# A change to a kernel

A Trainium2 kernel in raw Bass. Each change is traced through the code before it is run; then its result is given, and at the end why.

## The inputs

From the reference program:

~~~python
D_MODEL = 1024
BATCH = 1
SEQ = 256
DEPTH = 2
GRID_W = 64
CTX_LEN = 256
NORM_EPS = 1e-6
RW_HEAD_DIM = 64
RW_DIM = D_MODEL // 2
RW_HEADS = RW_DIM // RW_HEAD_DIM
RW_LORA_W = 32
RW_LORA_A = 32
RW_LORA_G = 96
RW_GN_EPS = 64e-5
RW_COLS = 3 * RW_DIM + 2 * RW_LORA_W + 2 * RW_LORA_A + RW_LORA_G
RW_SPLITS = (RW_DIM, 2 * RW_DIM, 3 * RW_DIM, 3 * RW_DIM + 2 * RW_LORA_W, 3 * RW_DIM + 2 * RW_LORA_W + 2 * RW_LORA_A)
MB_HEAD_DIM = 64
MB_DIM = D_MODEL // 2
MB_HEADS = MB_DIM // MB_HEAD_DIM
MB_GROUPS = 2
MB_STATE = 128
MB_CONV = 5
MB_CHUNK = 128
MB_XBC = MB_DIM + 2 * MB_GROUPS * MB_STATE
MB_COLS = MB_DIM + MB_XBC + 2 * MB_HEADS
MB_SPLITS = (MB_DIM, MB_DIM + MB_XBC)
MIX_IN = RW_COLS + MB_COLS
MIX_OUT = RW_DIM + MB_DIM
NA_HEAD_DIM = 64
NA_HEADS = D_MODEL // NA_HEAD_DIM
NA_KH = 8
NA_KW = 16
NA_QB = 16
NA_KB = 32
D_FF = 2816
N_EXPERTS = 8
TOP_K = 2
CONV_WIDTH = 3
D_CONV = 512
N_DIFF_HEADS = 4
DIFF_QK_DIM = 64
DIFF_V_DIM = 128
N_FOURIER_GROUPS = 8
def setup_inputs(seed=0):
    out = dict(first_inputs(seed))
    for name, value in second_inputs(seed + 1).items():
        if name != "x":
            out[name + "_2"] = value
    return out
def setup_inputs(seed=0):
    import zlib
    import numpy as np
    out = dict(_drawn_inputs(seed))
    spreads = {}
    factors = {'rw_w_up': 5.039,
     'rw_k_k': 2.896,
     'rw_k_a': 2.956,
     'rw_gn_w': 5.097,
     'rw_gn_b': 19.76,
     'mb_conv_b': 4.258,
     'mb_d': 4.603,
     'mb_norm_w': 2.811,
     'na_rpb': 27.257,
     'moe_router_b': 17.977,
     'ctx_2': 3.707,
     'ada_b_2': 5.807,
     'lambda_qk_2': 8.0,
     'subln_g_2': 8.0}
    for name, (base, spread) in spreads.items():
        noise = np.random.default_rng([zlib.crc32(name.encode()), seed]).standard_normal(out[name].shape)
        drawn = base * np.exp(spread * noise) if base else spread * noise
        out[name] = jnp.asarray(drawn.astype(out[name].dtype))
    for name, factor in factors.items():
        out[name] = (out[name] * factor).astype(out[name].dtype)
    return out
~~~

## The kernel

This version passes the check below. Parts that the changes do not touch are left out, as marked.

~~~python
import math
from contextlib import ExitStack
import numpy as np
import concourse.bass as bass
from concourse import mybir
F32 = mybir.dt.float32
ALU = mybir.AluOpType
ACT = mybir.ActivationFunctionType
AX = mybir.AxisListType
P = 128
D = 1024
KT = D // P
TC = 256
TL = 256
T = TC + TL
NCH = T // P
CTX, LAT = slice(0, TC), slice(TC, T)
SEQS = (CTX, LAT)
# ... lines 19 to 171 left out
    def did(self, engine, *names):
        self.count[engine] = self.count.get(engine, 0) + 1
        for name in names:
            assert (engine, name) not in self.values, (engine, name)
            self.values[engine, name] = self.count[engine]
        return 1
    def at(self, engine, name):
        return 1 if self.known is None else self.known[engine, name]
# ... lines 180 to 186 left out
def build(nc, w, out, counts, stop="end"):
    did, at, now = counts.did, counts.at, counts.now
    PE, AC, VE = "tensor", "scalar", "vector"
    PEM, ACM, VEM = "tensor, experts", "scalar, experts", "vector, experts"
    slots, first = plan_slots(w)
    with ExitStack() as ctx:
# ... lines 193 to 216 left out
        arena = sb("arena", 15872)
# ... lines 218 to 232 left out
        pe_done, act_done, vec_done = sem("pe_done"), sem("act_done"), sem("vec_done")
# ... lines 234 to 241 left out
        UNITS = [(d, step if d == 0 else step ^ 1, pg)
# ... lines 243 to 267 left out
        v_, k_, r_ = cut(arena, 2048, 4, T), cut(arena, 4160, 4, T), cut(mix_t, 2048, 4, T)
# ... lines 269 to 272 left out
        kk = cut(arena, 11328, 4, T)
# ... lines 274 to 295 left out
        ar = [take(m, 2, 256) for m in ("ym", "ring 2")]
# ... lines 297 to 345 left out
        which, w_pick, info = cut(small, 444, EXTRA, 16), cut(small, 524, EXTRA, 16), small[:, 604:620]
# ... lines 347 to 493 left out
        def _(pe):
# ... lines 495 to 598 left out
            for c in range(NCH):
                cs_ = slice(c * P, c * P + P)
                if c >= 2:
                    pe.wait_ge(vec_done, at(VE, ("bt", c - 2)))
                turned(("xt", c), lambda m: xb[:, m, cs_], 2 + c % 2)
                turned(("bt", c), lambda m: xb[:, 4 + m, cs_], 4 + c % 2, 2)
            for g in range(2):
                for c in range(NCH):
                    cs_ = slice(c * P, c * P + P)
                    i = mm(bank[g][:, c * P:c * P + P], xb[:, 4 + g, cs_], xb[:, 6 + g, cs_],
# ... lines 609 to 619 left out
            for d in range(2):
                for step in range(NCH):
                    c = step if d == 0 else step ^ 1
                    cs_ = slice(c * P, c * P + P)
# ... lines 624 to 639 left out
                    if u == 6:
                        pe.wait_ge(vec_done, at(VE, ("mods", 1)))
                        pe.wait_ge(act_done, at(AC, ("kk sq", 3)))
# ... lines 643 to 645 left out
                        i.then_inc(pe_done, did(PE, "kk sums"))
                    if u:
                        pe.wait_ge(vec_done, at(VE, ("unit", u - 1)))
                    if step:
                        for g in range(2):
                            i = mm(bank[3][:, 256 * g:256 * g + 256], xb[:, 6 + g, cs_],
# ... lines 652 to 655 left out
                    for h in range(8):
                        i = mm(bank[2][:, h * HD:h * HD + HD], mt[:, h, :],
                               xdt[:, c, h * HD:h * HD + HD], start=True, stop=True,
                               skip_group_check=True)
                    i.then_inc(pe_done, did(PE, ("y diag", u)))
                    pe.wait_ge(vec_done, at(VE, ("xd2", u)))
                    for g in range(2):
                        i = mm(bank[4][:, 256 * g:256 * g + 256], bt[:, c, g * P:g * P + P],
                               xd2[:, 256 * g:256 * g + 256], start=True, stop=True,
                               skip_group_check=True)
                    i.then_inc(pe_done, did(PE, ("states", u)))
                    u += 1
            pe.wait_ge(vec_done, at(VE, "kk var"))
            ada_turned(2)
            pe.wait_ge(vec_done, at(VE, ("shift", 8)))
            rkv_tile(9)
            pe.wait_ge(vec_done, at(VE, "kk rstd"))
            for j in range(4):
                mm(bank[j], const("heads")[32 * j:32 * j + 32, :], kk_var[32 * j:32 * j + 32, :],
                   start=True, stop=True).then_inc(pe_done, did(PE, ("kk", j)))
            rkv_tile(10)
            pe.wait_ge(vec_done, at(VE, ("mods", 2)))
            rkv_tile(11)
            def upwards(n):
                if n:
                    pe.wait_ge(vec_done, at(VE, ("w0", 1, n - 1)))
                    pe.wait_ge(act_done, at(AC, ("ic", 1, n - 1)))
                else:
                    pe.wait_ge(up_in, 4 * 16)
                    pe.wait_ge(act_done, at(AC, "tanh"))
                    pe.wait_ge(vec_done, at(VE, ("kk", 3)))
                ns = slice(n * P, n * P + P)
                for d in range(2):
                    ws, as_ = slice(32 * d, 32 * d + 32), slice(64 + 32 * d, 96 + 32 * d)
                    mm(bank[d], llw[ws, ns], upw[ws, :], start=True, stop=True
                       ).then_inc(pe_done, did(PE, ("w", d, n)))
                    mm(bank[2 + d], upw[as_, ns], llw[as_, :], start=True, stop=True
                       ).then_inc(pe_done, did(PE, ("ic", d, n)))
            upwards(0)
            rkv_tile(12)
            upwards(1)
            pe.wait_ge(vec_done, at(VE, ("shift", 9)))
            rkv_tile(13)
            upwards(2)
            upwards(3)
            pe.wait_ge(vec_done, at(VE, "ym end"))
            pe.wait_ge(vec_done, at(VE, ("shift", 12)))
            pe.wait_ge(vec_done, at(VE, ("w0", 1, 3)))
            for j in range(4):
                turned(("ym turned", j), lambda m: ym[:, m, j * P:j * P + P], LATE_BANKS[0][j])
            pe.wait_ge(act_done, at(AC, ("ic", 1, 3)))
            pe.wait_ge(vec_done, at(VE, ("shift", 13)))
            for c in range(NCH):
                turned(("vt", c), lambda m: v_[:, m, c * P:c * P + P], LATE_BANKS[1][c])
            pe.wait_ge(act_done, at(AC, "lg"))
            for j in range(4):
                pe.wait_ge(act_done, at(AC, ("norm ym", j)))
                mm(bank[LATE_BANKS[0][j]], gup[0:96, j * P:j * P + P], llg[0:96, :], start=True, stop=True
                   ).then_inc(pe_done, did(PE, ("gate", j)))
            for j in range(4):
                pe.wait_ge(act_done, at(AC, ("vt", j)))
                pe.wait_ge(vec_done, at(VE, ("rk", j)))
                mm(bank[LATE_BANKS[1][j]], const("head"), kdka[:, j, :], start=True, stop=True
                   ).then_inc(pe_done, did(PE, ("rk", j)))
            def decays(u):
                d, c, pg = UNITS[u]
                if u == 0:
                    pe.wait_ge(vec_done, at(VE, "bonus"))
                    pe.wait_ge(act_done, at(AC, ("gate", 3)))
                    pe.wait_ge(act_done, at(AC, ("sig", 1, 3)))
                for jj in range(2):
                    j = 2 * pg + jj
                    mm(bank[jj][:, 0:258], sig[d][:, c, j * P:j * P + P],
                       const("decay_f" if d == 0 else "decay_b", 258), start=True, stop=True
                       ).then_inc(pe_done, did(PE, ("decays", u, jj)))
            def by_token(u):
                pe.wait_ge(vec_done, at(VE, ("kh", u)))
                for m in range(4):
                    i = nc.tensor.transpose(bank[5][:, m * P:m * P + P],
                                            (bh if m < 2 else kh)[:, m % 2, :], ident)
# ... lines 736 to 741 stand in the diff
                            hp = slice(64 * q, 64 * q + 64)
                            i = mm(bank[banks[q]][:, 256 * jj:256 * jj + 256], src[hp, jj, :],
                                   ar[u % 2][hp, jj, :], start=True, stop=True, skip_group_check=True)
                i.then_inc(pe_done, did(PE, ("grams", u)))
            def grams_a(u):
                pe.wait_ge(vec_done, at(VE, ("bb", u, 1)))
                for jj in range(2):
                    for q in range(2):
                        hp = slice(64 * q, 64 * q + 64)
                        i = mm(bank[(6, 1)[q]][:, P * jj:P * jj + P], ar[u % 2][hp, jj, 0:P],
                               bh[hp, jj, :], start=True, stop=True, skip_group_check=True)
                i.then_inc(pe_done, did(PE, ("A", u)))
            def two(b, o, lhs, rhs):
                for m in range(2):
                    i = mm(bank[b][:, o + P * m:o + P * m + P], lhs[:, m, :], rhs[:, m, :],
                           start=True, stop=True, skip_group_check=True)
                return i
            def squared(name, u, p, i):
                two(POWER_BANK[p], 0, half_of(ED, i, p, 1), half_of(ED, i, p, 0)
                    ).then_inc(pe_done, did(PE, (name, u, p)))
            def grown(name, u, p, by, i, halves=(0,)):
                t_ = half_of(TD, i, p, 0)
                for half in halves:
                    ins = two(GROW_BANK[p], 256 * half, *((t_, by) if half else (by, t_)))
                ins.then_inc(pe_done, did(PE, (name, u, p)))
            def squares(u):
                pe.wait_ge(vec_done, at(VE, ("D0", u)))
                for p in range(2):
                    squared("E2", u, p, 0)
            def bridge(u, lv, p):
                if p == 0:
                    pe.wait_ge(vec_done, at(VE, ("bm", u, lv)))
                pe.wait_ge(vec_done, at(VE, (("T8 turned", u, p), ("Tm turned", u, 0, p), ("Tm", u, 1, p))[lv]))
                two(POWER_BANK[p], 0, bm[lv][:, 2 * p:2 * p + 2, :], half_of(TD, 1 - lv % 2, p, 1)
                    ).then_inc(pe_done, did(PE, ("Z", u, lv, p)))
            def merged(u, lv, p):
                pe.wait_ge(act_done, at(AC, ("Z", u, lv, p)))
                z = zt[:, 2 * p:2 * p + 2, :]
                grown(("Tm", lv), u, p, z, 1 - lv % 2, ((0,), (0, 1), (1,))[lv])
            decays(0)
            by_token(0)
            grams(0)
            grams_a(0)
            squares(0)
            for u, (d, c, pg) in enumerate(UNITS):
                last = u + 1 == len(UNITS)
                if not last:
                    decays(u + 1)
                pe.wait_ge(vec_done, at(VE, ("T1", u)))
                for p in range(2):
                    pe.wait_ge(act_done, at(AC, ("E2", u, p)))
                    grown("T2", u, p, half_of(ED, 1, p, 0), 0)
                    pe.wait_ge(vec_done, at(VE, ("E2 turned", u, p)))
                    squared("E4", u, p, 1)
                for p in range(2):
                    pe.wait_ge(act_done, at(AC, ("E4", u, p)))
                    pe.wait_ge(vec_done, at(VE, ("T2", u, p)))
                    grown("T4", u, p, half_of(ED, 0, p, 0), 1)
                    pe.wait_ge(vec_done, at(VE, ("E4 turned", u, p)))
                    squared("E8", u, p, 0)
                if not last:
                    by_token(u + 1)
                for p in range(2):
                    pe.wait_ge(act_done, at(AC, ("E8", u, p)))
                    pe.wait_ge(vec_done, at(VE, ("T4", u, p)))
                    grown("T8", u, p, half_of(ED, 1, p, 0), 0)
                if not last:
                    grams(u + 1)
                for p in range(2):
                    bridge(u, 0, p)
                for p in range(2):
                    merged(u, 0, p)
                pe.wait_ge(vec_done, at(VE, ("sin", u)))
                if not last:
                    pe.wait_ge(vec_done, at(VE, ("kb", u + 1, 0)))
                for jj in range(2):
                    mm(bank[0][:, P * jj:P * jj + P], ar[u % 2][:, jj, 0:P],
                       sin_[u % 2][:, jj, :], start=True, stop=False,
                       skip_group_check=True)
                    for q in range(2):
# ... lines 822 to 831 left out
                if not last:
# ... lines 833 to 837 left out
                if not last:
                    pe.wait_ge(vec_done, at(VE, ("kb", u + 1, 1)))
                for jj in range(2):
                    mm(bank[5][:, P * jj:P * jj + P], ar[u % 2][:, jj, P:2 * P],
# ... lines 842 to 856 left out
                if not last:
# ... lines 858 to 1154 left out
            outputs_back().then_inc(pe_done, did(PE, "back last"))
# ... lines 1156 to 1284 left out
            for g in range(KT):
                if g >= 2:
                    pe.wait_ge(act_done, at(AC, ("fm", g - 2)))
                for c in range(2):
                    for part in range(2):
                        i = mm(bank[4 + g % 2][:, 0:TL], fab[:, c, g, part * P:part * P + P],
                               dft[part][:, c, :], start=(c + part == 0), stop=(c + part == 2))
# ... lines 1292 to 1296 left out
        def _(ac):
# ... lines 1298 to 1370 left out
            def own(n):
# ... lines 1372 to 1376 left out
                else:
                    dst = llw if j == 12 else (r_, k_, v_)[j // 4][:, j % 4, :]
# ... lines 1379 to 1384 left out
            for u in range(8):
# ... lines 1386 to 1390 left out
                if 2 <= u < 6:
                    ac.wait_ge(vec_done, at(VE, ("shift", u)))
                    act(kk_sq[u - 2], k_[:, u - 2, :], ACT.Square, scale=col("rw_k_k", u - 2)
                        ).then_inc(act_done, did(AC, ("kk sq", u - 2)))
# ... lines 1395 to 1398 left out
            ac.wait_ge(vec_done, at(VE, "kk var"))
            act(kk_var, kk_var, ACT.Sqrt).then_inc(act_done, did(AC, "kk root"))
# ... lines 1401 to 1452 left out
            def bridge_out(u, lv):
                for p in range(2):
                    ac.wait_ge(pe_done, at(PE, ("Z", u, lv, p)))
                    copy(("Z", u, lv, p), zt[:, 2 * p:2 * p + 2, :], cut(bank[POWER_BANK[p]], 0, 2, P))
# ... lines 1457 to 1459 left out
            for u in range(len(UNITS)):
                last = u + 1 == len(UNITS)
                if not last:
# ... lines 1463 to 1465 left out
                if not last:
# ... lines 1467 to 1474 left out
                if not last:
# ... lines 1476 to 1482 left out
            def first_parts(ns):
                for n in ns:
# ... lines 1485 to 1487 left out
                    for s in range(2):
                        copy(("first part", n, s), sums[n % SUMS][:, s, :], chunk[2 * n % CHUNKS][:, 0, :],
# ... lines 1490 to 1647 left out
        def _(ve):
# ... lines 1649 to 1681 left out
            def residual(name, j, src, gate, seqs):
                for s in seqs:
                    part = src[:, SEQS[s]] if len(seqs) == 2 else src
                    V.scalar_tensor_tensor(hT[:, j, SEQS[s]], part, mod(*gate, j, s), hT[:, j, SEQS[s]],
# ... lines 1686 to 1711 left out
            def products_by_partition(ns):
                for n in ns:
                    b = LATER[n // ADA][0]
                    for k in range(KT):
# ... lines 1716 to 1718 left out
                        for s in range(2 if k else 0):
                            dst, cond = sums[n % SUMS][:, s, :], csil[:, b, k, s:s + 1]
                            if k == 1:
                                ve.wait_ge(act_done, at(AC, ("first part", n, s)))
# ... lines 1723 to 1725 left out
                            ins.then_inc(vec_done, did(VE, ("chunk", i) if k % 4 == 3 and s
                                                       else ("later part", n, k, s)))
            def columns_out(g):
# ... lines 1729 to 1733 left out
                for c in range(4):
# ... lines 1735 to 1740 left out
                    V.tensor_tensor(dst, src, add.rearrange("p (m t) -> p m t", t=4), ALU.add
                                    ).then_inc(vec_done, did(VE, ("later", of) if c == 3 else ("later part", of, c)))
# ... lines 1743 to 1753 left out
            def shift(n):
# ... lines 1755 to 1758 left out
                else:
                    rows_, prev, next_ = slice(0, P), col("mu_prev", j), col("mu_next", j)
                    dst = llw if j == 12 else (r_, k_, v_)[j // 4][:, j % 4, :]
# ... lines 1762 to 1771 left out
            for j in range(8):
# ... lines 1773 to 1776 left out
                for tap in range(1, 5):
                    name = ("conv", j) if tap == 4 else ("conv part", j, tap)
# ... lines 1779 to 1805 left out
            for d in range(2):
# ... lines 1807 to 1810 left out
                for step in range(NCH):
                    c = step if d == 0 else step ^ 1
                    last = P - 1 if d == 0 else 0
# ... lines 1814 to 1821 left out
                    for half in range(2):
                        tot = cut(bank[half], 0, 4, P)[:, :, last]
                        V.tensor_tensor(dcs[:, 4 * half:4 * half + 4], tot,
                                        cs[:, c, d, 4 * half:4 * half + 4], ALU.subtract
                                        ).then_inc(vec_done, did(VE, ("dcs part", u, half)))
# ... lines 1827 to 1837 left out
                    if u == 7:
                        ve.wait_ge(pe_done, at(PE, "kk sums"))
                        op("kk var", V.tensor_scalar(kk_var, bank[6], 1e-24, None, ALU.max))
# ... lines 1841 to 1844 left out
                    else:
                        op(("y", u), V.tensor_tensor(ym[:, c, :], ym[:, c, :], bank[2], ALU.add))
                    if step:
                        if step == 1 and d == 0:
                            ve.wait_ge(act_done, at(AC, "ecs"))
                        op(("off", u), V.tensor_tensor(
                            cut(dec_t, 0, 8, HD), cut(bank[3], 0, 8, HD),
                            wide(ecs[:, c, d, :][:, :, None], 8, HD), ALU.mult))
                        op(("y2", u), V.tensor_tensor(ym[:, c, :], ym[:, c, :], dec_t[:, 0:512], ALU.add))
                        op(("st", u), V.tensor_tensor(cut(st_m, 0, 8, HD), cut(st_m, 0, 8, HD),
                                                      wide(etot[:, :, None], 8, HD), ALU.mult))
                        ve.wait_ge(pe_done, at(PE, ("states", u)))
                        op(("unit", u), V.tensor_tensor(st_m, st_m, bank[4], ALU.add))
                    else:
                        ve.wait_ge(pe_done, at(PE, ("states", u)))
                        op(("unit", u), V.tensor_copy(st_m, bank[4]))
                    u += 1
            ve.wait_ge(act_done, at(AC, "kk root"))
            op("kk rstd", V.reciprocal(kk_var, kk_var))
            ada_out(2)
            scales([1])
            tmp = cut(mix_t, 0, NCH, RW)
            for c in range(NCH):
                op(("dx", c), V.tensor_tensor(cut(tmp[:, c, :], 0, 8, HD), cut(xt[:, c, :], 0, 8, HD),
                                              wide(row("mb_d", 8)[:, :, None], 8, HD), ALU.mult))
            op("ym 1", V.tensor_tensor(ym, ym, tmp, ALU.add))
            op("ym 2", V.tensor_tensor(ym, ym, zg, ALU.mult))
            shift(9)
            for j in range(4):
                ve.wait_ge(pe_done, at(PE, ("kk", j)))
                op(("kk", j), V.scalar_tensor_tensor(kk[:, j, :], k_[:, j, :], col("rw_k_k", j), bank[j],
                                                     ALU.mult, ALU.mult))
            op("ym sq", V.tensor_tensor(tmp, ym, ym, ALU.mult))
            op("ym ss", V.tensor_reduce(small[:, 416:424], cut(mix_t, 0, 8, 256), AX.X, ALU.add))
            op("ss_m", V.tensor_scalar(small[:, 416:424], small[:, 416:424], 1.0 / 256, RMS_EPS,
                                       ALU.mult, ALU.add))
            shift(10)
            def w0(n):
                for d in range(2):
                    ve.wait_ge(pe_done, at(PE, ("w", d, n)))
                    V.tensor_tensor(sig[d][:, n, :], bank[d], w0row[:, RW * d:RW * d + RW], ALU.add
                                    ).then_inc(vec_done, did(VE, ("w0", d, n)))
            def keyed(j):
                for d in range(2):
                    ve.wait_ge(act_done, at(AC, ("kd 0", d, j)))
                    V.tensor_tensor(kd[d][:, j, :], kd[d][:, j, :], k_[:, j, :], ALU.mult
                                    ).then_inc(vec_done, did(VE, ("kd", d, j)))
                    V.tensor_tensor(ic[d][:, j, :], ic[d][:, j, :], kk[:, j, :], ALU.mult
                                    ).then_inc(vec_done, did(VE, ("b", d, j)))
            def keys_by_query(j):
                ve.wait_ge(vec_done, at(VE, ("b", 1, j)))
                op(("rk 0", j), V.tensor_scalar(kdka[:, j, :], kd[0][:, j, :], col("rw_r_k", j), None, ALU.mult))
                op(("rk 1", j), V.scalar_tensor_tensor(kdka[:, j, :], kd[1][:, j, :], col("rw_r_k", 4 + j),
                                                       kdka[:, j, :], ALU.mult, ALU.add))
                op(("rk", j), V.tensor_tensor(kdka[:, j, :], kdka[:, j, :], r_[:, j, :], ALU.mult))
            w0(0)
            shift(11)
            ve.wait_ge(act_done, at(AC, "rs_m"))
            op("rs_m", V.reciprocal(small[:, 416:424], small[:, 424:432]))
            flat = ym.rearrange("p c (g n) -> p (c g) n", g=2)
            V.tensor_tensor(flat, flat, wide(small[:, 416:424][:, :, None], 8, 256), ALU.mult
                            ).then_inc(vec_done, did(VE, "ym end"))
            w0(1)
            shift(12)
            keyed(0)
            w0(2)
            keyed(1)
            shift(13)
            w0(3)
            keyed(2)
            keyed(3)
            for j in range(4):
                keys_by_query(j)
            for j in range(4):
                ve.wait_ge(pe_done, at(PE, ("rk", j)))
                V.tensor_tensor(bonus[:, j, :], bank[LATE_BANKS[1][j]], v_[:, j, :], ALU.mult
                                ).then_inc(vec_done, did(VE, "bonus" if j == 3 else ("bonus", j)))
            op("state 0", V.memset(state, 0.0))
            def decayed(u, part):
                d, c, pg = UNITS[u]
# ... lines 1925 to 1940 stand in the diff
                                        ).then_inc(vec_done, did(VE, ("sin", u) if jj else ("sin 0", u)))
            def masked(u, q):
                m_t = const("lower" if UNITS[u][0] else "upper", 256)
                ve.wait_ge(pe_done, at(PE, ("grams", u)))
                for name, b, dst in (("bb", (6, 1)[q], bb), ("kb", (0, 5)[q], kb)):
                    V.tensor_tensor(dst[u % 2][:, 2 * q:2 * q + 2, :], cut(bank[b], 0, 2, 256),
                                    wide(m_t[:, None, :], 2, 256), ALU.mult
                                    ).then_inc(vec_done, did(VE, (name, u, q)))
            def masked_a(u, q):
                m_a = const("upper" if UNITS[u][0] else "lower")
                ve.wait_ge(pe_done, at(PE, ("A", u)))
                V.tensor_tensor(dm[u % 2][:, 2 * q:2 * q + 2, :], cut(bank[(6, 1)[q]], 0, 2, P),
                                wide(m_a[:, None, :], 2, P), ALU.mult
                                ).then_inc(vec_done, did(VE, ("dm", u, q)))
            diag = wide(const("diag16")[:, None, None, :], 2, 2, P)
            eye = wide(ident[:, None, None, :], 2, 2, P)
            def whole(t, i, half):
                return t[i].rearrange("p q (f m n) -> p q f m n", f=2, m=2)[:, :, half]
            def heads(t):
                return t.rearrange("p (q m) n -> p q m n", q=2)
            def diagonal(u, part):
                if part == 0:
                    ve.wait_ge(vec_done, at(VE, ("bb", u, 1)))
                    V.tensor_tensor(whole(ED, 0, 0), heads(bb[u % 2][:, :, 0:P]), diag, ALU.mult
                                    ).then_inc(vec_done, did(VE, ("E0", u)))
                if part == 1:
                    ve.wait_ge(vec_done, at(VE, ("dm", u, 1)))
                    op(("D0", u), V.tensor_tensor(whole(ED, 0, 1), heads(dm[u % 2]), diag, ALU.mult))
                    V.tensor_tensor(whole(TD, 0, 0), whole(ED, 0, 1), eye, ALU.add
                                    ).then_inc(vec_done, did(VE, ("T1", u)))
            def power_turned(name, u, p, i):
                ve.wait_ge(act_done, at(AC, (name, u, p)))
                V.transpose(ED[i][:, p, 256:512], ED[i][:, p, 0:256]
                            ).then_inc(vec_done, did(VE, (name + " turned", u, p)))
            def grown(name, u, p, i, before):
                ve.wait_ge(vec_done, before)
                ve.wait_ge(pe_done, at(PE, (name, u, p)))
                V.tensor_tensor(TD[1 - i][:, p, 0:256], TD[i][:, p, 0:256], bank[GROW_BANK[p]][:, 0:256], ALU.add
                                ).then_inc(vec_done, did(VE, (name, u, p)))
            def inverse_turned(name, u, p, i, before):
                ve.wait_ge(vec_done, before)
                V.transpose(TD[i][:, p, 256:512], TD[i][:, p, 0:256]).then_inc(vec_done, did(VE, name))
            def merged(u, lv, p, before):
                ve.wait_ge(vec_done, before)
                ve.wait_ge(pe_done, at(PE, (("Tm", lv), u, p)))
                o, e = ((0, 256), (0, 512), (256, 512))[lv]
                i = 1 - lv % 2
                V.tensor_tensor(TD[1 - i][:, p, o:e], TD[i][:, p, o:e], bank[GROW_BANK[p]][:, o:e], ALU.add
                                ).then_inc(vec_done, did(VE, ("Tm", u, lv, p)))
# ... lines 1990 to 1996 stand in the diff
            for q in range(2):
                masked_a(0, q)
            diagonal(0, 0)
# ... lines 2000 to 2030 stand in the diff
                    merged(u, 1, p, at(VE, ("Tm turned", u, 0, p)))
                if not last:
                    for q in range(2):
                        masked_a(u + 1, q)
                    diagonal(u + 1, 0)
                for p in range(2):
# ... lines 2037 to 2042 stand in the diff
                op(("s sum", u), V.tensor_tensor(stt_, sin_[u % 2], cut(bank[6], 0, 2, P), ALU.add))
                for jj in range(2):
                    V.scalar_tensor_tensor(state[:, 4 * d + 2 * pg + jj, :], stt_[:, jj, :],
                                           ex[u % 2][:, jj, 257:258], const("head"), ALU.mult, ALU.mult
                                           ).then_inc(vec_done, did(VE, ("state 1" if jj else "state 0", u)))
                ve.wait_ge(pe_done, at(PE, ("y", u)))
                y_ = yt[:, c, 256 * pg:256 * pg + 256]
                if d == 0:
                    V.tensor_copy(y_, bank[5][:, 0:256]).then_inc(vec_done, did(VE, ("state", u)))
# ... lines 2052 to 2057 stand in the diff
            m_, v_h, rt_ = small[:, 32:64], small[:, 64:96], small[:, 96:128]
            op("yr sum", V.tensor_reduce(m_, yh, AX.X, ALU.add))
            op("yr mean", V.tensor_scalar(m_, m_, 1.0 / HD, None, ALU.mult))
            op("yr centre", V.tensor_tensor(yh, yh, wide(m_[:, :, None], 32, HD), ALU.subtract))
            op("yr sq", V.tensor_tensor(sq, yh, yh, ALU.mult))
            op("yr ss", V.tensor_reduce(v_h, sq, AX.X, ALU.add))
            op("yr var", V.tensor_scalar(v_h, v_h, 1.0 / HD, GN_EPS, ALU.mult, ALU.add))
            ve.wait_ge(act_done, at(AC, "yr root"))
            op("yr rstd", V.reciprocal(m_, rt_))
            op("yr norm", V.tensor_tensor(yh, yh, wide(m_[:, :, None], 32, HD), ALU.mult))
            for j in range(4):
                ve.wait_ge(act_done, at(AC, ("gn", j)))
                op(("gn bonus", j), V.tensor_tensor(mix[:, j, :], mix[:, j, :], bonus[:, j, :], ALU.add))
                V.tensor_tensor(mix[:, j, :], mix[:, j, :], gate[:, j, :], ALU.mult
                                ).then_inc(vec_done, did(VE, "o_rw" if j == 3 else ("o_rw", j)))
            ve.wait_ge(again_in, 2 * 16)
            for j in range(KT):
                ve.wait_ge(pe_done, at(PE, ("mix out", j)))
                residual("mix res", j, bank[MIX_BANKS[j % 5]], (0, 0, 2), (0, 1))
                if j >= 4:
                    products_by_partition(EARLY_PAIRS[j - 4])
            norm(1, slice(0, T))
            products_by_partition(pairs_of(1))
            for j in range(FT):
                ve.wait_ge(act_done, at(AC, ("sg", j)))
                ve.wait_ge(pe_done, at(PE, ("ffn3", "tile", j)))
                V.tensor_tensor(G[:, j, :], sg[j % 2], bank[2 * (j % 2) + 1], ALU.mult
                                ).then_inc(vec_done, did(VE, ("gu", j)))
                if j:
                    columns_out(j - 1)
                products_by_partition(pairs_of(j + 2))
            for n in range(KT):
                if n + 1 < KT:
                    products_by_partition(pairs_of(FT + n + 2))
                ve.wait_ge(pe_done, at(PE, ("ffn out", n)))
                residual("ffn res", n, bank[2 + n % 4], (0, 0, 5), (0, 1))
                columns_out(FT + n - 1)
            columns_out(FT + KT - 1)
            norm(2, slice(0, T))
            columns_out(FT + KT)
            ve.wait_ge(bias_in, 16)
            flat = rb.rearrange("p h (r k) -> p (h r) k", k=GRID_W)
            op("rb 0", V.tensor_tensor(flat, flat, wide(const("win", 64)[:, None, :], 96, 64), ALU.mult))
            op("rb", V.tensor_tensor(flat, flat, wide(const("out_win", 64)[:, None, :], 96, 64), ALU.add))
            def maxima(u):
                j, qt = NA_UNITS[u]
                i0 = (2 - 2 * qt) * GRID_W
                ve.wait_ge(pe_done, at(PE, ("s1", u)))
                for q in range(2):
                    s_lat = bank[2 * (u % 2) + q][:, LAT]
                    V.tensor_tensor(s_lat, s_lat, rb[:, 2 * j + q, i0:i0 + TL], ALU.add
                                    ).then_inc(vec_done, did(VE, ("s lat", u, q)))
                ve.wait_ge(vec_done, now(VE))
                for q in range(2):
                    V.tensor_reduce(negmax[:, u, q:q + 1], bank[2 * (u % 2) + q], AX.X, ALU.max,
                                    negate=True).then_inc(vec_done, did(VE, ("m1", u, q)))
            def output(u):
                j, qt = NA_UNITS[u]
                ve.wait_ge(pe_done, at(PE, ("o1", u)))
                V.tensor_tensor(cut(otok[:, qt, :], j * P, 2, HD), cut(bank[6], 128 * (u % 2), 2, HD),
                                wide(rsum[:, u, :][:, :, None], 2, HD), ALU.mult
                                ).then_inc(vec_done, did(VE, ("otok", u)))
            def output_turned(u):
                j, qt = NA_UNITS[u]
                ve.wait_ge(pe_done, at(PE, ("o1 turned", u)))
                V.tensor_copy(o1[:, j, qt * P:qt * P + P], bank[7][:, P * (u % 4):P * (u % 4) + P]
                              ).then_inc(vec_done, did(VE, ("o1", u)))
            n_units = len(NA_UNITS)
            maxima(0)
            for u in range(n_units):
                if u + 1 < n_units:
                    maxima(u + 1)
                ve.wait_ge(act_done, at(AC, ("exp1", u, 1)))
                op(("r1", u), V.reciprocal(rsum[:, u, :], esum[:, u, :]))
                if u >= 1:
                    output(u - 1)
                if u >= 2:
                    output_turned(u - 2)
            output(n_units - 1)
            output_turned(n_units - 2)
# ... lines 2138 to 2181 left out
            for i in range(2):
                op(("order part", i), V.tensor_tensor(cmp_[:, i], cut(const("first", 64), 0, NE, NE),
# ... lines 2184 to 2189 left out
                op(("which", i), V.scalar_tensor_tensor(which[:, i, :], order, float(i), over,
                                                        ALU.is_equal, ALU.mult))
# ... lines 2192 to 2265 left out
            ve.wait_ge(pe_done, at(PE, "back last"))
# ... lines 2267 to 2406 left out
~~~

## The check

Each version is built for the chip and then run in the instruction-level simulator with its race detector on. The run must end, and the outputs must be finite and agree with the reference within bounds. A version can fail by a data race, a semaphore race, a deadlock, NaN or inf, wrong values, a read of memory that it has not written, or a refusal by the build. The simulator fills memory that was never written with NaN and refuses most reads of bytes that still belong to an earlier tile. The race detector takes semaphore waits and drains, with what follows from them, as order. Queue order serves between TensorE's matmuls and transposes, except in the row-tile case below; on another engine it does not order a compute instruction's write after an earlier compute instruction's read, whatever the distance. It also counts as data races, when nothing orders them, two engines on one PSUM bank and 32-partition quadrant, reads included; two matmuls from different row tiles of one tiling mode into one bank and quadrant; and two Pool instructions in which different Q7 cores both read or both write the same 16 partitions, the cores being counted from each operand's start partition. A wait on an engine's compute instruction covers its earlier compute instructions. Most reads of SBUF or PSUM bytes last written under another tensor's name are refused, padding included.

## Change 1, to the kernel above

~~~diff
--- before.py
+++ after.py
@@ -736,6 +736,7 @@
                 i.then_inc(pe_done, did(PE, ("bkt", u)))
             def grams(u):
                 pe.wait_ge(act_done, at(AC, ("bkt", u)))
+                pe.wait_ge(vec_done, at(VE, ("ar r", u)))
                 for jj in range(2):
                     for banks, src in (((6, 1), bh), ((0, 5), kh)):
                         for q in range(2):
@@ -1925,16 +1926,18 @@
                 js, cs_, e = slice(2 * pg, 2 * pg + 2), slice(c * P, c * P + P), ex[u % 2]
                 if part == 0:
                     ve.wait_ge(act_done, at(AC, ("ei", u, 1)))
-                    V.scalar_tensor_tensor(ar[u % 2][:, :, 0:P], kk[:, js, cs_], -1.0, e[:, :, P:2 * P],
-                                           ALU.mult, ALU.mult).then_inc(vec_done, did(VE, ("ar a", u)))
-                    V.tensor_tensor(ar[u % 2][:, :, P:2 * P], r_[:, js, cs_], e[:, :, 0:P], ALU.mult
-                                    ).then_inc(vec_done, did(VE, ("ar r", u)))
-                if part == 1:
                     V.tensor_tensor(bh, ic[d][:, js, cs_], ei, ALU.mult
                                     ).then_inc(vec_done, did(VE, ("bh", u)))
+                if part == 1:
                     V.tensor_tensor(kh, kd[d][:, js, cs_], ei, ALU.mult
                                     ).then_inc(vec_done, did(VE, ("kh", u)))
                 if part == 2:
+                    V.scalar_tensor_tensor(ar[u % 2][:, :, 0:P], kk[:, js, cs_], -1.0, e[:, :, P:2 * P],
+                                           ALU.mult, ALU.mult).then_inc(vec_done, did(VE, ("ar a", u)))
+                if part == 3:
+                    V.tensor_tensor(ar[u % 2][:, :, P:2 * P], r_[:, js, cs_], e[:, :, 0:P], ALU.mult
+                                    ).then_inc(vec_done, did(VE, ("ar r", u)))
+                if part == 4:
                     for jj in range(2):
                         V.tensor_scalar(sin_[u % 2][:, jj, :], state[:, 4 * d + 2 * pg + jj, :],
                                         e[:, jj, 256:257], None, ALU.mult
@@ -1990,7 +1993,7 @@
             def bridge_mask(u, lv):
                 off = wide(const(("off32", "off64", "off128")[lv])[:, None, :], 4, P)
                 V.tensor_tensor(bm[lv], dm[u % 2], off, ALU.mult).then_inc(vec_done, did(VE, ("bm", u, lv)))
-            for part in range(3):
+            for part in range(5):
                 decayed(0, part)
             for q in range(2):
                 masked(0, q)
@@ -2000,31 +2003,34 @@
             diagonal(0, 1)
             for p in range(2):
                 power_turned("E2", 0, p, 1)
+            for lv in range(3):
+                bridge_mask(0, lv)
             for u, (d, c, pg) in enumerate(UNITS):
                 last = u + 1 == len(UNITS)
                 grown("T2", u, 0, 0, at(VE, ("T1", u)))
                 if not last:
                     decayed(u + 1, 0)
                 power_turned("E4", u, 0, 0)
+                if not last:
+                    decayed(u + 1, 1)
                 grown("T2", u, 1, 0, at(VE, ("T1", u)))
                 power_turned("E4", u, 1, 0)
                 grown("T4", u, 0, 1, at(VE, ("T2", u, 0)))
                 if not last:
-                    decayed(u + 1, 1)
+                    decayed(u + 1, 2)
                 grown("T4", u, 1, 1, at(VE, ("T2", u, 1)))
-                bridge_mask(u, 0)
                 for p in range(2):
                     grown("T8", u, p, 0, at(VE, ("T4", u, p)))
+                    if not last and p == 0:
+                        decayed(u + 1, 3)
                     inverse_turned(("T8 turned", u, p), u, p, 1, at(VE, ("T8", u, p)))
                 if not last:
-                    decayed(u + 1, 2)
-                bridge_mask(u, 1)
+                    decayed(u + 1, 4)
                 if not last:
                     masked(u + 1, 0)
                 for p in range(2):
                     merged(u, 0, p, at(VE, ("T8", u, p)))
                     inverse_turned(("Tm turned", u, 0, p), u, p, 0, at(VE, ("Tm", u, 0, p)))
-                bridge_mask(u, 2)
                 if not last:
                     masked(u + 1, 1)
                 for p in range(2):
@@ -2037,6 +2043,7 @@
                     merged(u, 2, p, at(VE, ("Tm", u, 1, p)))
                 if not last:
                     diagonal(u + 1, 1)
+                    bridge_mask(u + 1, 0)
                     for p in range(2):
                         power_turned("E2", u + 1, p, 1)
                 ve.wait_ge(pe_done, at(PE, ("s", u)))
@@ -2052,6 +2059,9 @@
                 else:
                     V.tensor_tensor(y_, y_, bank[5][:, 0:256], ALU.add
                                     ).then_inc(vec_done, did(VE, ("state", u)))
+                if not last:
+                    bridge_mask(u + 1, 1)
+                    bridge_mask(u + 1, 2)
                 ve.wait_ge(vec_done, now(VE))
             yh = yt.rearrange("p c (h n) -> p (c h) n", n=HD)
             sq = cut(arena, 11328, 32, HD)
~~~

### Trace

1. The diff in order.
 - PE `grams(u)`: one more wait, `("ar r", u)` on `vec_done`.
 - VE `decayed`: three parts become five: `bh` (with the `ei` wait), `kh`, `ar a`, `ar r`, `sin`. Buffers: `bh`, `kh`, `ar[u % 2]`, `sin_[u % 2]`, `ex[u % 2]`, `ei`.
 - Start-up: `range(3)` becomes `range(5)`, and `bridge_mask(0, lv)` runs for lv 0, 1, 2 before the loop.
 - Loop: parts 0 to 4 of u+1 are spread from after `T2 (u,0)` to after the T8 turns. The three `bridge_mask(u, ·)` calls go.
 - `bridge_mask(u + 1, 0)` follows `diagonal(u + 1, 1)`. Masks 1 and 2 of u+1 follow the `y_` write, before `ve.wait_ge(vec_done, now(VE))`.
 No shape, bank number or semaphore is new.

2. Names and coverage of the parts. At start-up, parts 0 to 4 give bh, kh, ar a, ar r, sin for u=0 once each. In the loop, u=0 issues parts 0,1,2,3,4 for unit 1, the middle trip u=3 issues them for unit 4, and u=6 issues them for unit 7. u=7 has `last` true and issues none. Part 3 sits under `p == 0`, so it is issued once. The assert in `did` meets no repeated key. Masks: three for unit 0 before the loop, then 0, 1, 2 for u+1 in trips 0 to 6. Each of the eight units has all three, once.

3. Does `ar` still have its inputs, now that part 0 no longer computes it? `ar a` and `ar r` read `ex[u % 2]`, `kk` and `r_`. The wait `("ei", u, 1)` stands ahead of `bh` in part 0, so it precedes parts 2 and 3 on VE, just as it preceded them before. A wait on an ACT instruction covers its earlier ones. `bh` and `kh` keep the same wait for `ei`.

4. Is `bh` overwritten too early? Its write for u+1 was after `T4 (u,0)` and is now after `grown("T2", u, 0, ...)`, which waits for PE's `("T2", u, 0)`. The printed readers of `bh` for unit u are `by_token(u)`, `grams(u)` and `grams_a(u)`. For u=0 the PE queue is `decays(0)`, `by_token(0)`, `grams(0)`, `grams_a(0)`, `squares(0)`, `decays(1)`, then `grown("T2", 0, 0, ...)`. All three readers come before T2. For u=3, `by_token(3)` and `grams(3)` are issued in PE trip 2. The place of `grams_a(3)` is in left-out lines, but T2(3) needs D0(3), which needs `("dm", 3, 1)`, which waits for `("A", 3)`. So the T2 wait covers all three. The same holds for `kh`, whose printed readers are `by_token` and `grams`.

5. Do the `ar` halves overwrite a live slot? Unit u+1 writes slot (u+1)%2, last used by unit u-1. Its late readers are the x and y matmuls of u-1, and VE waited for `("y", u-1)` at the end of trip u-1. For u=1 the slot is `ring 2`, which is now written later than before, not earlier. No matmul of unit u reads that slot.

6. Does PE read `ar` before it is written? Previously `kh` came after `ar r`, so the wait for `("kh", u)` in `by_token` carried `ar` as well. Now kh(u+1) precedes both `ar` writes, so the wait through `("bkt", u)` no longer covers them. `grams` reads `ar[u % 2][hp, jj, :]`, and the added `pe.wait_ge(vec_done, at(VE, ("ar r", u)))` covers both halves, since `ar a` is earlier on VE. `grams_a` waits for `("bb", u, 1)`, which VE issues after `ar r`. The y matmul waits for `("sin", u)`, part 4, also later. The added line closes the gap.

7. Can that wait close a cycle? Trip u=0: PE reaches grams(1) after issuing T8(0,0) and T8(0,1). VE reaches ar r(1) after `grown("T8", 0, 0, ...)`, which needs only PE's T8(0,0), ahead of grams(1). ar a(1) follows T4(0,0), also ahead. by_token(1) stands before T8 on PE and needs kh(1); VE issues kh(1) after T2(0,0), ei(1,1) and the E4 turn of p=0. ei(1,1) was already awaited right after T2(0,0) in the old order. E4(0,0) on PE needs `("E2 turned", 0, 0)`, issued before the loop on VE. No backward edge is found. u=3 has the same order, and u=7 has no such waits.

8. Bank 5 under an earlier kh. by_token(u+1) writes bank 5, which VE reads for `y_` of u-1. kh(u+1) is issued in VE trip u, after that read and after the trip-end wait on `now(VE)`. Banks 0 and 1 hold decays(u+1), which ACT evaluates. grams(u+1) comes after bkt(u+1) on ACT, by_token(u+1) waits for kh(u+1), and that stands behind the ei wait. Bank 6 was read by `s sum` of u-1, earlier on VE than ar r(u+1). No access moves ahead of its reader.

9. Masks: is `dm` complete when read? The Trainium skill's Vector page says the pipeline flush does not make a same-engine read-after-write safe, so a wait is needed. `bridge_mask(0, ·)` and `bridge_mask(u+1, 0)` follow `diagonal(·, 1)`, which executes `ve.wait_ge(vec_done, at(VE, ("dm", u, 1)))` for that unit. Masks 1 and 2 of u+1 come later still. All of `dm` is covered, since q=0 precedes q=1.

10. Is `dm` rewritten under a mask read? Masks of u+1 read slot (u+1)%2 in trip u. The next writer of that slot is `masked_a(u + 3, ·)` in trip u+2. Masks 1 and 2 are followed by the `now(VE)` wait of trip u, so that write comes behind a wait on the reads. For unit 0, slot 0 is rewritten in trip 1, after the wait ending trip 0.

11. Is `bm` rewritten under PE? bm[0] of u+1 is written after both `merged(u, 2, p)` calls, which wait for PE's `(("Tm", 2), u, p)`. Those matmuls need Z(u,2,p), so bridges 0, 1 and 2 of unit u are all done. Masks 1 and 2 come later. PE's `("bm", u, lv)` waits now name earlier VE instructions, so they add no stall. Could bm[0] and bm[1] share bytes? The old order wrote mask 1 with no wait for `bridge(u, 0)`, so a passing version needs them apart. The same holds for 1 against 2. Whether 0 and 2 share, and what else `bm` may alias, stands in left-out lines.

12. Start-up writes of `bm`. They now precede trip 0, but follow `power_turned("E2", 0, 1, 1)`, which waits for ACT's E2(0,1). That covers ACT through bkt(0) and PE through `squares(0)`. An older tenant read by a DMA cannot be judged.

13. ACT's reuse of `ei` and `ex` is left out. ex(u+1) takes the slot of u-1, whose last VE reader is the state update late in trip u-1. A sufficient wait for it lies after kh(u) and ar r(u), both issued in trip u-1 in either order. The reordering therefore leaves no printed hole. Later reuse of `kk` or `r_` under a wait for `("kh", 7)` would be one, but no such line is printed.

14. VE hazards around the moved blocks. `bridge_mask` held no waits, so removing it takes none away. `grown("T8", ...)` still waits for `("T4", u, p)`. `sin` for u+1 reads a state last written by unit u-1 or earlier, before the preceding trip-end wait, or by the memset. The operands are the same instructions on the same tiles, so their legality does not change.

15. Weighing. The riskiest new access is `grams(u)` reading `ar` after the kh/ar swap, closed by the added wait for `("ar r", u)`. Next is the early overwrite of `bh` and `kh`, closed by the T2 wait. What remains is aliasing or reuse waits in unseen lines. The forecast is that the version passes.

Verdict before the run: it passes the check (chance of passing: 88 in 100).

### Result

The version passed the check. It also gave the right result on a Trainium2 chip.

## Why change 1 passed

A near version failed with a data race:

~~~text
RaceCondition: Single-core race (core 0)
READ(arena) without proper synchronization with prior op WRITE(arena) which is DVE instruction #330, but this READ is only synchronized with DVE instructions through #329.
Prior Instruction I-17278 : DVE TensorScalarPtr out=[dt.float32@arena_set+14664:[[15872, 128], [256, 2], [1, 128]]] in=[dt.float32@arena_set+11328:[[15872, 128], [512, 2], [1, 128]], -1, dt.float32@arena_set+13504:[[15872, 128], [258, 2], [1, 128]]] op0=AluOpType.mult reverse0=False op1=AluOpType.mult reverse1=False apply_transpose=False is_tensor_scalar_addr=False is_scalar_tensor_tensor=True is_tensor_tensor_scan=False negate_second_output=False  update:S[vec_done]++1
[cut]
~~~

From that version to this one:

~~~diff
--- before.py
+++ after.py
@@ -737,4 +737,5 @@
             def grams(u):
                 pe.wait_ge(act_done, at(AC, ("bkt", u)))
+                pe.wait_ge(vec_done, at(VE, ("ar r", u)))
                 for jj in range(2):
                     for banks, src in (((6, 1), bh), ((0, 5), kh)):
~~~

`grams(u)` on TensorE reads both halves of `ar[u % 2]`, which VectorE writes. In the kernel before the change, `ar a` and `ar r` were issued ahead of `kh`. The wait for `("kh", u)` in `by_token` therefore covered them, and the chain through `("bkt", u)` carried that to `grams`. After the change, `kh` is part 1 and the two `ar` writes are parts 2 and 3, so that chain ends before them. The line that restores the order is `pe.wait_ge(vec_done, at(VE, ("ar r", u)))`. By the checker's rule, a wait on an engine's compute instruction covers its earlier compute instructions, so this one wait also covers `ar a`.

The near version differs only by that line. Its message names the unordered write as DVE #330, a multiply by -1 whose input starts at `arena` 11328, the base of `kk`. That is the `ar a` instruction. The READ was ordered only through #329. In the start-up loop `kh` comes directly before `ar a`, so #329 is likely `kh` of unit 0 and the reader likely a matmul of `grams(0)`; the printed message does not name the reader. `grams_a` waits for `("bb", u, 1)` and the y matmul for `("sin", u)`, both later on VectorE than `ar r`.

The trace in hindsight. The forecast was right. Step 6 decided it: it saw that the wait for `("kh", u)` no longer reaches the `ar` writes, and it closed the gap with the added wait. The near version's message confirms that gap. Steps 2, 7 and 13 miscount the units. `UNITS` runs over `d`, `step` and `pg`, and `yt` needs both directions, all four chunks (`NCH` is 4) and both `pg`, so there are sixteen units and the last is 15, not 7. The guard `last` is taken from `len(UNITS)`, so what those steps conclude about coverage and cycles still holds. Steps 4, 11, 12 and 13 leaned on left-out lines: the place of `grams_a(u + 1)`, the layout of `bm`, earlier tenants of its bytes, and ACT's reuse of `ei` and `ex`. Step 11 also argued from the old order having passed. The pass settles these doubts for the checker, and step 7's doubt about a cycle as well. The chip run gave the right result.

To carry over. When writes on one engine are reordered, list each reader on another engine that was covered only because its write came before the instruction waited on, and check that a wait now names the last of those writes or a later compute instruction of that engine.
